# A change to a kernel

A Trainium2 kernel in Tile. Each change is traced through the code before it is run; then its result is given, and at the end why.

## The inputs

From the reference program:

~~~python
D_MODEL = 2048
BATCH = 1
SEQ = 256
DEPTH = 1
MIX_WIDTH = D_MODEL // 2
N_BRANCHES = 3
EPS = 1e-6
CHUNK = 128
GM_WIDTH = MIX_WIDTH
GM_GROUP_CH = 128
GM_GROUPS = GM_WIDTH // GM_GROUP_CH
S5_WIDTH = MIX_WIDTH
S5_GROUP_CH = 16
S5_GROUPS = S5_WIDTH // S5_GROUP_CH
S5_STATE = 64
DT_MIN = 1e-3
DT_MAX = 1e-1
SB_WIDTH = MIX_WIDTH
SB_HEAD_DIM = 128
SB_HEADS = SB_WIDTH // SB_HEAD_DIM
SB_BLOCK = 128
PROJ_COLS = 2 * GM_WIDTH + S5_WIDTH + 3 * SB_WIDTH + N_BRANCHES * D_MODEL
D_FF = 4 * D_MODEL
CHUNK_2 = 64
D_A = 768
K_A = 31
POOL_WINDOWS = (2, 4, 8, 16)
N_POOL_GROUPS = 4
POOL_GROUP = 128
D_B = N_POOL_GROUPS * POOL_GROUP
D_C = 768
K_C = 3
D_IN = 2 * D_A + D_B + 3 * D_C
N_BRANCH = 3
D_FF_2 = 4 * D_MODEL
_first_inputs = second_inputs
_narrow_inputs = second_inputs
_drawn_inputs = setup_inputs
def setup_inputs(seed=0):
    out = dict(first_inputs(seed))
    for name, value in second_inputs(seed + 1).items():
        if name != "x":
            out[name + "_2"] = value
    return out
def setup_inputs(seed=0):
    import zlib
    import numpy as np
    out = dict(_drawn_inputs(seed))
    spreads = {}
    factors = {'gm_norm_g': 3.339,
     's5_lambda_re': 64.0,
     's5_lambda_im': 30.184,
     's5_log_dt': 30.168,
     's5_b_re': 42.136,
     's5_b_im': 42.216,
     's5_c_re': 41.984,
     's5_c_im': 41.72,
     's5_b_glu': 29.852}
    for name, (base, spread) in spreads.items():
        noise = np.random.default_rng([zlib.crc32(name.encode()), seed]).standard_normal(out[name].shape)
        drawn = base * np.exp(spread * noise) if base else spread * noise
        out[name] = __import__('jax').numpy.asarray(drawn.astype(out[name].dtype))
    for name, factor in factors.items():
        out[name] = (out[name] * factor).astype(out[name].dtype)
    return out
~~~

## The kernel

This version passes the check below. Parts that the changes do not touch are left out, as marked.

~~~python
import math
from contextlib import ExitStack
import numpy as np
import concourse.bass as bass
import concourse.tile as tile
from concourse import mybir
from concourse._compat import with_exitstack
F32 = mybir.dt.float32
F32R = mybir.dt.float32r
I32 = mybir.dt.int32
AF = mybir.ActivationFunctionType
ALU = mybir.AluOpType
PSUM = bass.MemoryType.PSUM
P = 128
T = 256
D = 2048
EPS = 1e-6
WIDE = ("gg", "ao", "bo", "co", "s5", "q", "k", "v", "wo", "mi", "mo", "o2", "up", "dn")
DEBUG = True
KT = D // P
SLOTS = 8
UW = SLOTS * P
UNIT_NS = SLOTS * 325
VEC = [
    ("g1", 16), ("b_gate", 48), ("gm_g", 8), ("lre", 32), ("lim", 32), ("ldt", 32),
    ("s5_d", 8), ("b_glu", 8), ("g2", 16), ("gf", 16), ("gmix", 16), ("b_gate2", 48),
    ("b_glu2", 12), ("wdwa", 186), ("bdwa", 6), ("lng", 6), ("lnb", 6), ("pscale", 4),
    ("wdwc", 18), ("gmlp", 16), ("gfin", 16),
]
VOFF = {}
_o = 0
for _n, _w in VEC:
    VOFF[_n] = _o
    _o += _w
VECW = _o
CST = [("ident", 128), ("tri", 128), ("ones", 128), ("mask", 384), ("causal", 128), ("poolr", 64)]
COFF = {}
_o = 0
for _n, _w in CST:
    COFF[_n] = _o
    _o += _w
CSTW = _o
POOL_W = (2, 4, 8, 16)
def plan():
    units = []
    def full(arr, col, key, kt=KT, k0=0):
        s = [(arr, k0 + k, col, key) for k in range(kt)]
        for i in range(0, kt, SLOTS):
            units.append(s[i:i + SLOTS])
    for m in range(8):
        full("w_in", 16 + m, ("s5", m))
    for m in range(8):
        full("w_in", 8 + m, ("gv", m))
    for h in range(8):
        full("w_in", 24 + h, ("q", h))
        full("w_in", 32 + h, ("k", h))
        full("w_in", 40 + h, ("v", h))
    for m in range(8):
        full("w_in", m, ("gu", m))
    def gate(n, m):
        full("w_in", 48 + 16 * n + m, ("ga%d" % n, m))
    for m in range(2):
        gate(0, m)
        gate(2, m)
    for m in range(16):
        if m >= 1 and m + 1 < 16:
            gate(0, m + 1)
            gate(2, m + 1)
        full("br0", m, ("br0", m), 8)
        full("br2", m, ("br2", m), 8)
    for m in range(3):
        gate(1, m)
    for m in range(8):
        full("w_glu", m, ("glu", m), 8)
    for m in range(16):
        if m >= 3:
            gate(1, m)
        full("br1", m, ("br1", m), 8)
    for m in range(16):
        full("w_out", m, ("wo", m))
    for f in range(2):
        for m in range(32):
            full("w_mlp_in", 32 * f + m, ("mi%d" % f, m))
        for m in range(16):
            full("w_mlp_out", m, ("mo%d" % f, m), 32, 32 * f)
    for j in range(6):
        full("w_in_2", 6 + j, ("zg", j))
        full("w_in_2", j, ("zv", j))
    for j in range(6):
        full("w_in_2", 22 + j, ("gc", j))
        full("w_in_2", 28 + j, ("xv", j))
        full("w_in_2", 16 + j, ("gb", j))
    for j in range(4):
        full("w_in_2", 12 + j, ("zb", j))
    flat = []
    def more(arr, col, key, kt):
        flat.extend((arr, k, col, key) for k in range(kt))
    def gates2(m):
        more("w_gate_2", 16 + m, ("gg1", m), KT)
        more("w_gate_2", 32 + m, ("gg2", m), KT)
    gates2(0)
    for m in range(16):
        if m + 1 < 16:
            gates2(m + 1)
        more("b_out", m, ("bo", m), 4)
        more("c_out", m, ("co", m), 6)
    more("w_gate_2", 0, ("gg0", 0), KT)
    for m in range(16):
        if m + 1 < 16:
            more("w_gate_2", m + 1, ("gg0", m + 1), KT)
        more("a_out", m, ("ao", m), 6)
    units += [flat[i:i + SLOTS] for i in range(0, len(flat), SLOTS)]
    for m in range(16):
        full("w_o_2", m, ("o2", m))
    for f in range(2):
        for m in range(32):
            full("w_up_2", 32 * f + m, ("up%d" % f, m))
        for m in range(16):
            full("w_down_2", m, ("dn%d" % f, m), 32, 32 * f)
    return units
def wide(key):
    return key[0][:2] in WIDE
class Body:
    def __init__(self, ctx, tc, wts, xT, vec, cst, bcmp, bpad, cpad, gmw, gmb, wgrp, out):
        self.ctx, self.tc, self.nc = ctx, tc, tc.nc
        self.wts, self.xT, self.vecd, self.cstd = wts, xT, vec, cst
        self.bcmp, self.bpad, self.cpad, self.gmw, self.gmb, self.wgrpd, self.out = bcmp, bpad, cpad, gmw, gmb, wgrp, out
        self.units = plan()
        self.vcost, self.acost, self.vlast = 0.0, 0.0, None
        self.late = []
        self.bgs = []
        self.n = 0
        self.pending = []
        self.names = 0
    def nm(self, s):
        self.names += 1
        return "%s_%d" % (s, self.names)
    def vadd(self, out, rate, fixed, *ins):
        n = 1
        for d in out.shape[1:]:
            n *= d
        self.vcost += n * rate + fixed
        if any(not isinstance(a, float) and a.tensor.name == self.vlast for a in ins):
            self.vcost += 125
        self.vlast = out.tensor.name
    def tt(self, out, a, b, op):
        self.nc.vector.tensor_tensor(out=out, in0=a, in1=b, op=op)
        self.vadd(out, 1.04, 70, a, b)
    def mul(self, out, a, b):
        self.tt(out, a, b, ALU.mult)
    def add(self, out, a, b):
        self.tt(out, a, b, ALU.add)
    def sub(self, out, a, b):
        self.tt(out, a, b, ALU.subtract)
    def ts(self, out, a, s1, op0, s2=None, op1=None):
        if op1 is None:
            self.nc.vector.tensor_scalar(out, a, s1, None, op0=op0)
        else:
            self.nc.vector.tensor_scalar(out, a, s1, s2, op0=op0, op1=op1)
        self.vadd(out, 0.52, 130, a)
    def stt(self, out, a, s, b, op0, op1):
        self.nc.vector.scalar_tensor_tensor(out=out, in0=a, scalar=s, in1=b, op0=op0, op1=op1)
        self.vadd(out, 1.04, 130, a, b)
    def aadd(self, out, fixed):
        n = 1
        for d in out.shape[1:]:
            n *= d
        self.acost += n * 0.83 + fixed
    def act(self, out, in_, func, **kw):
        self.nc.scalar.activation(out=out, in_=in_, func=func, **kw)
        self.aadd(out, 200 + 95 * sum(not isinstance(v, float) for v in kw.values()))
    def cp(self, out, in_):
        self.nc.scalar.copy(out, in_)
        self.aadd(out, 100)
    def mm(self, out, lhsT, rhs, start=True, stop=True):
        self.nc.tensor.matmul(out, lhsT, rhs, start=start, stop=stop)
    def tp(self, out, in_):
        self.nc.tensor.transpose(out, in_, self.C("ident"))
    def V(self, name, i=0, w=1):
        o = VOFF[name] + i
        return self.vec[:, o:o + w]
    def C(self, name):
        o = COFF[name]
        return self.cst[:, o:o + dict(CST)[name]]
    def b1(self, nm="b1"):
        if nm in ("zg", "pl", "va", "lo") and self.phlb is not None:
            return self.pc.tile([P, T], F32, tag="b1b", name=self.nm(nm), bufs=10)
        return self.pb1.tile([P, T], F32, tag="b1", name=self.nm(nm), bufs=self.nb1)
    def take(self, what, n=1):
        while self.free[what] < n:
            yield 1
        self.free[what] -= n
    def give(self, what, n=1):
        self.free[what] += n
    def bps(self):
        yield from self.take("bg")
        return self.pps.tile([P, 512], F32, tag="bg", name=self.nm("bg"), bufs=4)
    def hl(self, which="hl"):
        pool, n = (self.phl, self.nhl) if which == "hl" else (self.phlb, 16)
        return pool.tile([P, 2 * T], F32R, tag=which, name=self.nm(which), bufs=n)
    def hl_parts(self, v, which="hl", scale=None):
        t = self.hl(which)
        hi, lo = t[:, 0:T], t[:, T:2 * T]
        if scale is None:
            self.cp(hi, v)
            return t, lambda: self.sub(lo, v, hi.bitcast(F32))
        self.act(hi, v, AF.Copy, scale=scale)
        return t, lambda: self.stt(lo, v, scale, hi.bitcast(F32), ALU.mult, ALU.subtract)
    def to_hl(self, v, which="hl", scale=None):
        t, low = self.hl_parts(v, which, scale)
        self.late.append(low)
        return t
    def hl_gen(self, v, which="hl", scale=None):
        t, low = self.hl_parts(v, which, scale)
        yield 1
        low()
        return t
    def spawn(self, gen, last=False):
        self.bgs.append([gen, 0, last])
        self.bgs.sort(key=lambda e: e[2])
    def run_bg(self, credit, acredit=1e9, force=False, only=None):
        v0, a0 = self.vcost, self.acost
        for e in list(self.bgs):
            if only is not None and e[2] != only:
                continue
            while force or (e[1] <= self.n and self.vcost - v0 < credit and self.acost - a0 < acredit):
                try:
                    r = next(e[0])
                except StopIteration:
                    self.bgs.remove(e)
                    break
                if r:
                    e[1] = self.n + r
                    break
        return self.vcost - v0, self.acost - a0
    def need(self, d, k):
        i = 0
        while k not in d:
            if i == 0 and DEBUG:
                print("forced", k, "at unit", self.n)
            i += 1
            assert i < 2000, k
            self.run_bg(0, force=True, only=False if i < 300 else None)
        return d[k]
    def tokens(self, *src):
        ps = yield from self.bps()
        for i, x in enumerate(src):
            for h in range(2):
                self.mm(ps[:, 2 * i + h:2 * i + h + 1], x[:, 128 * h:128 * h + 128], self.C("ones")[:, 0:1])
        return ps[:, 0:2 * len(src)]
    def warm(self, func):
        t = self.ptk.tile([P, 4], F32, tag="warm", name=self.nm("wm"), bufs=1)
        self.nc.vector.memset(t, 1.0)
        self.act(t, t, func)
    def tok(self, n=2):
        return self.ptk.tile([P, 4], F32, tag="tk", name=self.nm("tk"), bufs=12)[:, 0:n]
    def rsqrt(self, v):
        t, y = self.tok(), self.tok()
        self.act(t, v, AF.Sqrt)
        yield 0
        self.nc.vector.reciprocal(y, t)
        self.vcost += 100
        for _ in range(2):
            self.mul(t, y, y)
            self.stt(t, t, -0.5, v, ALU.mult, ALU.mult)
            self.stt(y, t, 1.5, y, ALU.add, ALU.mult)
        return y
    def spread(self, y):
        ps = yield from self.bps()
        for h in range(2):
            self.mm(ps[:, 128 * h:128 * h + 128], y[:, h:h + 1].to_broadcast([P, P]), self.C("ident"))
        return ps[:, 0:T]
    def spread_sb(self, y, nm):
        ps = yield from self.spread(y)
        yield 1
        r = self.b1(nm)
        self.cp(r, ps)
        self.give("bg")
        return r
    def rstd(self, src, n, nm="r"):
        ps = yield from self.tokens(src)
        yield 1
        v = self.tok()
        self.ts(v, ps, 1.0 / n, ALU.mult, EPS, ALU.add)
        self.give("bg")
        y = yield from self.rsqrt(v)
        yield 1
        r = yield from self.spread_sb(y, nm)
        return r
    def ss_feed(self, key, v, first, scale=None):
        kw = {} if scale is None else {"scale": scale}
        if first:
            self.SS[key] = self.b1("ss")
            self.act(self.SS[key], v, AF.Square, **kw)
        else:
            t = self.b1("sq")
            self.act(t, v, AF.Square, **kw)
            self.late.append(lambda: self.add(self.SS[key], self.SS[key], t))
    def norm_gen(self, key, n=D):
        if key != "x":
            yield 1
        self.R[key] = yield from self.rstd(self.SS[key], n)
    def load(self, n):
        if n >= len(self.units):
            return
        t = self.pw.tile([P, UW], F32, tag="raw", name=self.nm("raw"), bufs=4)
        self.nc.sync.dma_start(out=t, in_=self.wts[n])
        self.raws[n] = t
    def split_hi(self, n):
        if n >= len(self.units):
            return
        raw = self.raws[n]
        hi = self.pw.tile([P, UW], F32R, tag="hi", name=self.nm("hi"), bufs=3)
        lo = self.pw.tile([P, UW], F32R, tag="lo", name=self.nm("lo"), bufs=3)
        self.nc.scalar.copy(hi, raw)
        self.w[n] = (hi, lo)
    def split_lo(self, n):
        if n >= len(self.units):
            return
        hi, lo = self.w[n]
        self.nc.vector.tensor_tensor(out=lo, in0=self.raws.pop(n), in1=hi.bitcast(F32), op=ALU.subtract)
        self.vlast = None
    def split(self, n):
        self.split_hi(n)
        self.split_lo(n)
    def matmuls(self, n):
        hi, lo = self.w.pop(n)
        for s, (_, k, _, key) in enumerate(self.units[n]):
            if key not in self.ps:
                self.ps[key] = [self.pps.tile([P, 2 * T], F32, tag="mm", name=self.nm("mm"), bufs=4), 0]
            ps, done = self.ps[key]
            total = self.total[key]
            x = self.rhs(key, k)
            wh, wl = hi[:, s * P:(s + 1) * P], lo[:, s * P:(s + 1) * P]
            last = done == total - 1
            if wide(key):
                self.mm(ps, wh, x, start=(done == 0), stop=False)
                self.mm(ps[:, T:2 * T], wl, x[:, 0:T], start=False, stop=last)
            else:
                self.mm(ps[:, 0:T], wh, x[:, 0:T], start=(done == 0), stop=False)
                self.mm(ps[:, 0:T], wh, x[:, T:2 * T], start=False, stop=False)
                self.mm(ps[:, 0:T], wl, x[:, 0:T], start=False, stop=last)
            self.ps[key][1] = done + 1
            if done == total - 1:
                self.pending.append((key, ps))
                del self.ps[key]
    def rhs(self, key, k):
        g = key[0]
        if g in ("s5", "q", "k", "v", "gv", "gu", "ga0", "ga1", "ga2"):
            return self.h1[k]
        if g == "br0":
            return self.need(self.ya, k)
        if g == "br2":
            return self.need(self.yc, k)
        if g == "br1":
            return self.yb[k]
        if g == "glu":
            return self.need(self.g5h, k)
        if g in ("wo", "o2"):
            return self.mg[k]
        if g[:2] in ("mi", "up"):
            return self.h2[k]
        if g[:2] in ("mo", "dn"):
            return self.ff[k % 32]
        if g in ("zg", "zv", "gc", "xv", "gb", "zb", "gg0", "gg1", "gg2"):
            return self.h3[k]
        return self.need({"ao": self.za, "bo": self.zb, "co": self.zc}[g], k)
    def take_low(self, key, ps):
        if not wide(key) or key[0][:2] in ("mo", "dn", "wo", "o2"):
            return None
        t = self.b1("lo")
        self.cp(t, ps[:, T:2 * T])
        return t
    def evac(self, key, ps, low):
        g, m = key
        if low is not None:
            self.add(low, low, ps[:, 0:T])
            ps = low
        elif not wide(key):
            ps = ps[:, 0:T]
        getattr(self, "ev_" + g.rstrip("0123456789") if g not in ("s5", "o2") else "ev_" + g)(g, m, ps)
    def scale_ready(self, key):
        g = key[0]
        if g in ("s5", "q", "k", "v", "gv", "gu", "ga0", "ga1", "ga2"):
            return "x" in self.R
        if g[:2] in ("mi", "up"):
            return {"mi": "h2", "up": "h4"}[g[:2]] in self.R
        if g[0] == "z" or g[:2] in ("gc", "xv", "gb", "gg"):
            return "h3" in self.R
        return True
    def scaled(self, ps, r, nm):
        t = self.b1(nm)
        self.mul(t, ps, self.need(self.R, r))
        return t
    def add_both(self, x, ps):
        self.add(x, x, ps[:, 0:T])
        self.add(x, x, ps[:, T:2 * T])
    def ev_s5(self, g, m, ps):
        r = self.need(self.R, "x")
        self.mul(self.u5[:, m].rearrange("p (i c) -> p c i", c=64), ps.rearrange("p (c i) -> p c i", i=4),
                 r.rearrange("p (c i) -> p c i", i=4))
        self.s5_ready = m + 1
    def ev_q(self, g, m, ps):
        self.qkv[g, m] = self.scaled(ps, "x", "q")
    ev_k = ev_q
    def ev_v(self, g, m, ps):
        self.ev_q(g, m, ps)
        self.spawn(self.attention(m))
    def ev_gv(self, g, m, ps):
        t = self.gv[m] = self.scaled(ps, "x", "gv")
        self.act(t, t, AF.Gelu_apprx_tanh)
        self.ss_feed("gm", t, m == 0)
        if m == 7:
            self.spawn(self.gmlp())
    def ev_gu(self, g, m, ps):
        t = self.scaled(ps, "x", "gu")
        self.act(t, t, AF.Gelu_apprx_tanh)
        self.gu[m] = t
    def ev_ga(self, g, m, ps):
        t = self.scaled(ps, "x", "sg")
        self.act(t, t, AF.Sigmoid, bias=self.V("b_gate", 16 * int(g[2]) + m))
        self.sg[g[2], m] = t
    def ev_br(self, g, m, ps):
        t = self.sg.pop((g[2], m))
        self.mul(t, t, ps)
        if g == "br0":
            self.pm[m] = t
        elif g == "br2":
            self.add(self.pm[m], self.pm[m], t)
            if m == 15:
                self.br_done = True
        else:
            if m == 0:
                self.phase2()
            p = self.pm.pop(m)
            self.add(t, t, p)
            self.mg[m] = self.to_hl(t, "hlb")
    def ev_glu(self, g, m, ps):
        t = self.b1("glu")
        self.act(t, ps, AF.Sigmoid, bias=self.V("b_glu", m))
        y = self.b1("yb")
        self.mul(y.rearrange("p (c i) -> p i c", i=4), t.rearrange("p (i c) -> p i c", c=64),
                 self.u5[:, m].rearrange("p (i c) -> p i c", c=64))
        self.yb[m] = self.to_hl(y)
    def prefetch_x(self, m):
        if m % 4:
            return
        t = self.pc.tile([P, 4, T], F32, tag="x1", name=self.nm("x1"), bufs=4)
        self.nc.gpsimd.dma_start(out=t, in_=self.xT[:, m:m + 4, :])
        for j in range(4):
            self.x1[m + j] = t[:, j]
        self.x1g[m // 4] = t
    def ev_wo(self, g, m, ps):
        x = self.x1[m]
        self.add_both(x, ps)
        self.h2[m] = self.to_hl(x, "hl", self.V("g2", m))
        self.ss_feed("h2", x, m == 0)
        if m == 15:
            self.spawn(self.norm_gen("h2"))
    def ff_feed(self, r, m, ps):
        t = self.b1("ff")
        self.stt(t, ps, 0.0, self.need(self.R, r), ALU.max, ALU.mult)
        self.act(t, t, AF.Square)
        self.ff[m] = self.to_hl(t, "hl" if m < 16 else "hlb")
    def ev_mi(self, g, m, ps):
        self.ff_feed("h2", m, ps)
    def ev_mo(self, g, m, ps):
        x = self.x1[m]
        self.add_both(x, ps)
        if g == "mo1":
            self.h3[m] = self.to_hl(x, "hl", self.gfm[:, m:m + 1])
            self.ss_feed("n1", x, m == 0)
            self.ss_feed("n2", x, m == 0, self.V("gf", m))
            if m == 15:
                self.spawn(self.norm_mid())
    def norm_mid(self):
        yield 1
        ps = yield from self.tokens(self.SS["n1"], self.SS["n2"])
        yield 1
        va, vb = self.tok(), self.tok()
        self.ts(va, ps[:, 0:2], 1.0 / D, ALU.mult, EPS, ALU.add)
        self.ts(vb, va, EPS, ALU.mult)
        self.stt(vb, ps[:, 2:4], 1.0 / D, vb, ALU.mult, ALU.add)
        self.give("bg")
        rb = yield from self.rsqrt(vb)
        yield 1
        self.R["h3"] = yield from self.spread_sb(rb, "rb")
        ra = yield from self.rsqrt(va)
        yield 1
        ra = yield from self.spread_sb(ra, "ra")
        for m in range(16):
            x = self.x1[m]
            self.stt(x, x, self.V("gf", m), ra, ALU.mult, ALU.mult)
            yield 0
        self.y_ready[0] = True
    def ev_zg(self, g, m, ps):
        t = self.scaled(ps, "h3", "zg")
        self.act(t, t, AF.Sigmoid, bias=self.V("b_glu2", 6 + m))
        self.sg["z", m] = t
    def ev_zv(self, g, m, ps):
        t = self.scaled(ps, "h3", "zv")
        u = self.pad("ua", 30)
        self.stt(u[:, 30:30 + T], t, self.V("b_glu2", m), self.sg.pop(("z", m)), ALU.add, ALU.mult)
        self.spawn(self.conv_a(m, u), True)
    def pad(self, nm, w):
        t = self.pc.tile([P, 30 + T], F32, tag="pad", name=self.nm(nm), bufs=8)
        self.nc.gpsimd.memset(t[:, 0:w], 0.0)
        return t
    def conv_a(self, j, u):
        a = self.b1("va")
        self.ts(a, u[:, 0:T], self.V("wdwa", 31 * j), ALU.mult, self.V("bdwa", j), ALU.add)
        yield 0
        for k in range(1, 31):
            self.stt(a, u[:, k:k + T], self.V("wdwa", 31 * j + k), a, ALU.mult, ALU.add)
            yield 0
        self.va[j] = a
        if len(self.va) == 6:
            self.spawn(self.lnorm())
    def lnorm(self):
        s = self.b1("s")
        self.add(s, self.va[0], self.va[1])
        for j in range(2, 6):
            self.add(s, s, self.va[j])
            yield 0
        yield 2
        ps = yield from self.tokens(s)
        yield 1
        mu = self.tok()
        self.ts(mu, ps, 1.0 / 768, ALU.mult)
        self.give("bg")
        yield 1
        mu = yield from self.spread_sb(mu, "mu")
        yield 1
        for j in range(6):
            self.sub(self.va[j], self.va[j], mu)
            yield 0
        for j in range(6):
            t = self.b1("sq")
            self.act(t, self.va[j], AF.Square)
            yield 1
            if j:
                self.add(s, s, t)
            else:
                s = t
        yield 2
        r = yield from self.rstd(s, 768)
        yield 1
        for j in range(6):
            self.mul(self.va[j], self.va[j], r)
            yield 0
            if j % 2:
                self.spawn(self.silu(j - 1))
                self.spawn(self.silu(j))
    def silu(self, j):
        yield 1
        v, t, y = self.va[j], self.b1("t"), self.b1("y")
        self.act(t, v, AF.Sigmoid, scale=self.V("lng", j), bias=self.V("lnb", j))
        self.ts(y, v, self.V("lng", j), ALU.mult, self.V("lnb", j), ALU.add)
        yield 1
        self.mul(y, y, t)
        yield 1
        self.za[j] = yield from self.hl_gen(y)
    def ev_gc(self, g, m, ps):
        self.sg[g, m] = self.scaled(ps, "h3", "gc")
    def ev_xv(self, g, m, ps):
        t = self.scaled(ps, "h3", "xv")
        u = self.pad("uc", 2)
        self.mul(u[:, 2:2 + T], t, self.sg.pop(("gc", m)))
        self.sg["uc", m] = u
    def ev_gb(self, g, m, ps):
        t = self.scaled(ps, "h3", "gb")
        self.spawn(self.conv_c(m, self.sg.pop(("uc", m)), t))
    def conv_c(self, j, u, gb):
        a = self.b1("vc")
        self.ts(a, u[:, 0:T], self.V("wdwc", 3 * j), ALU.mult)
        for k in (1, 2):
            self.stt(a, u[:, k:k + T], self.V("wdwc", 3 * j + k), a, ALU.mult, ALU.add)
        yield 0
        self.mul(a, a, gb)
        self.zc[j] = yield from self.hl_gen(a)
    def ev_zb(self, g, m, ps):
        u = self.pad("ub", 16)
        self.mul(u[:, 16:16 + T], ps, self.need(self.R, "h3"))
        self.spawn(self.pool_b(m, u))
    def pool_b(self, j, u):
        w = POOL_W[j]
        cur, step = u, 1
        while step < w:
            nxt = self.pc.tile([P, 30 + T], F32, tag="pad", name=self.nm("pl"), bufs=8)
            lo = 2 * step - 1
            self.add(nxt[:, lo:16 + T], cur[:, lo:16 + T], cur[:, lo - step:16 + T - step])
            cur, step = nxt, 2 * step
            yield 0
        s = cur[:, 16:16 + T]
        self.mul(s[:, 0:16], s[:, 0:16], self.C("poolr")[:, 16 * j:16 * j + 16])
        t = self.b1("pl")
        self.stt(t, s, 1.0 / w, u[:, 16:16 + T], ALU.mult, ALU.subtract)
        yield 2
        ps = (yield from self.bps())[:, 0:T]
        self.mm(ps, self.wgrp[:, j, :], t)
        yield 1
        self.zb[j] = yield from self.hl_gen(ps, "hl", self.V("pscale", j))
        self.give("bg")
    def ev_gg(self, g, m, ps):
        t = self.scaled(ps, "h3", "gg")
        self.act(t, t, AF.Sigmoid, bias=self.V("b_gate2", 16 * int(g[2]) + m))
        self.sg[g[2], m] = t
    def ev_bo(self, g, m, ps):
        t = self.sg.pop(("1", m))
        self.mul(t, t, ps)
        self.pm[m] = t
    def ev_co(self, g, m, ps):
        t = self.sg.pop(("2", m))
        self.mul(t, t, ps)
        self.add(self.pm[m], self.pm[m], t)
    def ev_ao(self, g, m, ps):
        t = self.sg.pop(("0", m))
        self.mul(t, t, ps)
        self.add(t, t, self.pm.pop(m))
        self.mg[m] = self.to_hl(t, "hlb")
    def ev_o2(self, g, m, ps):
        self.need(self.y_ready, 0)
        x = self.x1[m]
        self.add_both(x, ps)
        self.h2[m] = self.to_hl(x, "hl", self.V("gmlp", m))
        self.ss_feed("h4", x, m == 0)
        if m == 15:
            self.spawn(self.norm_gen("h4"))
    def ev_up(self, g, m, ps):
        self.ff_feed("h4", m, ps)
    def ev_dn(self, g, m, ps):
        x = self.x1[m]
        self.add_both(x, ps)
        if g == "dn1":
            self.ss_feed("fin", x, m == 0)
            if m == 0:
                self.warm(AF.Sqrt)
            self.act(x, x, AF.Copy, scale=self.V("gfin", m))
            if m == 15:
                self.spawn(self.final())
    def final(self):
        ps = yield from self.tokens(self.SS["fin"])
        v = self.tok()
        self.ts(v, ps, 1.0 / D, ALU.mult, EPS, ALU.add)
        y = yield from self.rsqrt(v)
        ps = yield from self.spread(y)
        r = self.b1("r")
        self.cp(r, ps)
        sent = 0
        for m in range(16):
            x = self.x1[m]
            if m % 3 == 2:
                self.nc.gpsimd.tensor_tensor(out=x, in0=x, in1=r, op=ALU.mult)
            else:
                self.mul(x, x, ps)
            if m in (0, 1, 3, 7, 11, 15):
                q = self.nc.scalar if m in (1, 7, 15) else self.nc.sync
                q.dma_start(out=self.out[:, sent:m + 1, :], in_=self.x1g[m // 4][:, sent % 4:m % 4 + 1, :])
                sent = m + 1
    def attention(self, h):
        q, k, v = (self.qkv.pop((g, h)) for g in "qkv")
        yield from self.take("at", 3)
        zp = yield from self.bps()
# ... lines 664 to 669 left out
        def at(nm):
            return self.pa.tile([P, 384], F32, tag="at", name=self.nm(nm), bufs=6)
# ... lines 672 to 706 left out
    def gmlp(self):
        while not self.us_done:
            yield 1
        wb = self.pa.tile([P, 2, 8, 128], F32, tag="gu", name="gmw", bufs=1)
# ... lines 711 to 723 left out
    def gm_pair(self, i, w, b):
# ... lines 725 to 731 left out
        vs = self.pa.tile([P, 512], F32, tag="wt", name=self.nm("gms"), bufs=2)
# ... lines 733 to 740 left out
        ts = []
# ... lines 742 to 770 left out
    def s5_tables(self):
        st = self.pa.tile([P, 10, 32], F32, tag="st", name="st", bufs=1)
        sti = self.pa.tile([P, 32], I32, tag="sti", name="sti", bufs=1)
        self.AR = self.pa.tile([P, 11, 32], F32, tag="AR", name="AR", bufs=1)
        self.AI = self.pa.tile([P, 11, 2, 32], F32, tag="AI", name="AI", bufs=1)
        self.K = self.pa.tile([P, 2, 32], F32, tag="K", name="K", bufs=1)
# ... lines 777 to 806 left out
        AR, AI = self.AR, self.AI
# ... lines 808 to 813 left out
        are, aim = AR[:, 0, :], AI[:, 0, 1, :]
# ... lines 815 to 844 left out
    def s5(self):
        yield from self.s5_tables()
        AR, AI, u5 = self.AR, self.AI, self.u5
        kb = [self.pa.tile([P, 3, P], F32, tag="kb", name=self.nm("kb"), bufs=2) for _ in range(2)]
        for t in kb:
            self.nc.gpsimd.memset(t, 0.0)
        def T(i):
            return self.pa.tile([P, 512], F32, tag="T%d" % i, name=self.nm("T"), bufs=1)
        E, US = None, None
# ... lines 854 to 866 left out
        for half in range(2):
            ts = slice(16 * half, 16 * half + 16)
            AB = self.pa.tile([P, 2, 16, 4, 16], F32, tag="AB", name=self.nm("AB"), bufs=1)
            Bc = self.pa.tile([P, 2, 16, 16], F32, tag="Cq", name=self.nm("Bc"), bufs=1)
# ... lines 871 to 882 left out
            if half == 0:
# ... lines 884 to 886 left out
                US = self.pa.tile([P, 16, 2, 64], F32, tag="gu", name="US", bufs=1)
# ... lines 888 to 895 left out
                E = self.pa.tile([P, 2, 32, 65], F32, tag="S", name="E", bufs=1)
# ... lines 897 to 899 left out
            for j in range(5):
# ... lines 901 to 910 left out
                if j < 4:
                    yield from self.take("wt")
                    W = self.pa.tile([P, 512], F32, tag="wt", name=self.nm("wt"), bufs=2)
# ... lines 914 to 925 left out
        V = E[:, :, :, 1:65].rearrange("p r t (b j) -> p r t b j", j=8)
# ... lines 927 to 947 left out
        for qd in range(4):
            sl = slice(8 * qd, 8 * qd + 8)
            C = self.pa.tile([P, 2, 8, 32], F32, tag="Cq", name=self.nm("Cq"), bufs=1)
            B = self.pa.tile([P, 2, 8, 32], F32, tag="Bq", name=self.nm("Bq"), bufs=1)
            self.nc.gpsimd.dma_start(out=C, in_=self.cpad[:, qd])
            self.nc.gpsimd.dma_start(out=B, in_=self.bpad[:, qd])
            CA = self.pa.tile([P, 4, 2, 8, 32], F32, tag="AB", name=self.nm("CA"), bufs=1)
# ... lines 955 to 990 left out
            for bl in range(2):
# ... lines 992 to 1000 left out
                for ri in range(2):
                    for i in range(3):
                        for q in range(4):
                            self.mm(ps[pp[q], 64 * i:64 * i + 64], CA[:, i + 1, ri, 4 * bl + q, :],
                                    E[:, ri, 4 * m + q, 0:64], False, ri == 1 and i == 2)
                yield 1
                self.stt(u5[:, m], u5[:, m], self.V("s5_d", m), ps, ALU.mult, ALU.add)
# ... lines 1008 to 1013 left out
        lows = []
        for m in range(8):
            t, low = self.hl_parts(u5[:, m])
            lows.append((m, t, low))
        yield 1
        for m, t, low in lows:
            low()
            self.g5h[m] = t
            yield 0
    def phase2(self):
        while self.bgs:
            self.run_bg(0, force=True)
        self.ctx_a.close()
        self.phlb = self.ctx.enter_context(self.tc.tile_pool(name="hlb", bufs=1))
        self.pc = self.ctx.enter_context(self.tc.tile_pool(name="pc", bufs=1))
        self.wgrp = self.pc.tile([P, 4, 128], F32, tag="wgrp", name="wgrp", bufs=1)
        self.nc.gpsimd.dma_start(out=self.wgrp, in_=self.wgrpd)
        self.gfm = self.pc.tile([P, 16], F32, tag="gfm", name="gfm", bufs=1)
        self.mul(self.gfm, self.V("gf", 0, 16), self.V("gmix", 0, 16))
    def start(self):
        nc = self.nc
        xs = self.pa.tile([P, 16, T], F32, tag="S", name="xs", bufs=1)
        nc.scalar.dma_start(out=self.vec[:, 0:16], in_=self.vecd[:, 0:16])
        self.warm(AF.Sqrt)
        for i in range(4):
            nc.sync.dma_start(out=xs[:, 4 * i:4 * i + 4, :], in_=self.xT[:, 4 * i:4 * i + 4, :])
            if i in (0, 2):
                self.load(i // 2)
        for i in range(2, 4):
            self.load(i)
        nc.sync.dma_start(out=self.vec[:, 16:], in_=self.vecd[:, 16:])
        nc.sync.dma_start(out=self.cst, in_=self.cstd)
        self.h1 = {}
        ss = [self.pa.tile([P, 4, T], F32, tag=g, name=self.nm("sq"), bufs=1) for g in ("gu", "AB")]
        ss += [self.u5[:, 0:4], self.u5[:, 4:8]]
        def feed(i):
            for k in range(4 * i, 4 * i + 4):
                self.h1[k], low = self.hl_parts(xs[:, k, :], "hl", self.V("g1", k))
                low()
        def square(i):
            self.act(ss[i], xs[:, 4 * i:4 * i + 4, :], AF.Square)
        feed(0)
        self.split(0)
        feed(1)
        feed(2)
        self.split(1)
        feed(3)
        def gen():
            for i in range(4):
                square(i)
            yield 1
            self.add(ss[0], ss[0], ss[1])
            self.add(ss[2], ss[2], ss[3])
            s = ss[0]
            self.add(s, s, ss[2])
            self.add(s[:, 0:2], s[:, 0:2], s[:, 2:4])
            self.SS["x"] = self.b1("ss")
            self.add(self.SS["x"], s[:, 0, :], s[:, 1, :])
            yield 2
            yield from self.norm_gen("x")
            self.spawn(self.s5(), True)
        self.spawn(gen())
    def run(self):
        ctx, tc, nc = self.ctx, self.tc, self.nc
        self.nb1, self.nhl = 27, 32
        cp = ctx.enter_context(tc.tile_pool(name="const", bufs=1))
        self.pw = ctx.enter_context(tc.tile_pool(name="w", bufs=1))
        self.pb1 = ctx.enter_context(tc.tile_pool(name="b1", bufs=1))
        self.phl = ctx.enter_context(tc.tile_pool(name="hl", bufs=1))
        self.ptk = ctx.enter_context(tc.tile_pool(name="tk", bufs=1))
        self.pps = ctx.enter_context(tc.tile_pool(name="ps", bufs=1, space=PSUM))
        self.ctx_a = ExitStack()
        self.phlb = None
        self.pa = self.ctx_a.enter_context(tc.tile_pool(name="pa", bufs=1))
        self.u5 = self.pa.tile([P, 8, T], F32, tag="u5", name="u5", bufs=1)
        self.vec = cp.tile([P, VECW], F32, name="vec")
        self.cst = cp.tile([P, CSTW], F32, name="cst")
        self.raws, self.w, self.ps = {}, {}, {}
        self.R, self.SS = {}, {}
        self.free = {"bg": 4, "at": 6, "wt": 2}
        self.total = {}
        for u in self.units:
            for s in u:
                self.total[s[3]] = self.total.get(s[3], 0) + 1
        for d in ("qkv", "gv", "gu", "sg", "pm", "ya", "yb", "yc", "g5h", "mg", "x1", "x1g", "h2",
                  "h3", "ff", "va", "za", "zb", "zc", "y_ready"):
            setattr(self, d, {})
        self.s5_ready = 0
        self.us_done = False
        self.br_done = False
        N = len(self.units)
        first = {}
        for i, u in enumerate(self.units):
            first.setdefault(u[0][3], i)
        with tc.manual_schedule():
            self.start()
            self.load(4)
            self.load(5)
            credit = acredit = 0.0
            for n in range(N):
                self.n = n
                self.load(n + 6)
                v0, a0 = self.vcost, self.acost
                ready = []
                while self.pending and (self.scale_ready(self.pending[0][0]) or len(self.pending) >= 3):
                    key, ps = self.pending.pop(0)
                    ready.append((key, ps, self.take_low(key, ps)))
                self.split_hi(n + 2)
                for e in ready:
                    self.evac(*e)
                self.split_lo(n + 2)
                late, self.late = self.late, []
                for f in late:
                    f()
                if n + 4 < N:
                    k = self.units[n + 4][0][3]
                    if k[0] == "wo" and first[k] == n + 4:
                        self.prefetch_x(k[1])
                self.matmuls(n)
                credit = min(credit + UNIT_NS - 1135 - (self.vcost - v0), 3000.0)
                acredit = min(acredit + UNIT_NS - 950 - (self.acost - a0), 3000.0)
                if credit > 0 and acredit > 0:
                    v, a = self.run_bg(credit, acredit)
                    credit, acredit = credit - v, acredit - a
            self.n = N
            for key, ps in self.pending:
                self.evac(key, ps, self.take_low(key, ps))
            for f in self.late:
                f()
            while self.bgs:
                self.n += 1
                self.run_bg(1e9)
@with_exitstack
def tile_kernel(ctx, tc, *aps):
    Body(ctx, tc, *aps).run()
def _pcol(a):
    return np.asarray(a).reshape(-1, P).T
def _layout(i):
    f = np.float32
    g = lambda n: np.asarray(i[n])
    W = {
        "w_in": g("w_in")[0], "br0": g("w_branch")[0, 0], "br1": g("w_branch")[0, 1], "br2": g("w_branch")[0, 2],
        "w_glu": g("s5_w_glu")[0], "w_out": g("w_out")[0], "w_mlp_in": g("w_mlp_in")[0],
        "w_mlp_out": g("w_mlp_out")[0], "w_in_2": g("w_in_2")[0], "w_gate_2": g("w_gate_2")[0],
# ... lines 1158 to 1160 left out
    units = plan()
    wts = np.empty((len(units), P, UW), f)
    for n, u in enumerate(units):
        for s, (a, k, m, _) in enumerate(u):
            wts[n, :, s * P:(s + 1) * P] = W[a][k * P:(k + 1) * P, m * P:(m + 1) * P]
    xT = np.ascontiguousarray(g("x")[0].reshape(T, KT, P).transpose(2, 1, 0))
    def states(a):
        return a.reshape(32, 2, 64).transpose(1, 2, 0).reshape(P, 32)
    ldt = np.repeat(g("s5_log_dt")[0][:, None], 64, axis=1)
    cols = {
        "g1": _pcol(g("norm1_g")), "b_gate": _pcol(g("b_gate")), "gm_g": _pcol(g("gm_norm_g")),
# ... lines 1172 to 1175 left out
        "wdwa": g("w_dw_a_2")[0].reshape(31, 6, P).transpose(2, 1, 0).reshape(P, 186),
        "bdwa": _pcol(g("b_dw_a_2")), "lng": _pcol(g("ln_g_a_2")), "lnb": _pcol(g("ln_b_a_2")),
        "pscale": _pcol(g("pool_scale_2")),
        "wdwc": g("w_dw_c_2")[0].reshape(3, 6, P).transpose(2, 1, 0).reshape(P, 18),
        "gmlp": _pcol(g("g_mlp_2")), "gfin": _pcol(g("g_final_2")),
    }
    vec = np.concatenate([cols[n] for n, _ in VEC], axis=1)
    s = np.arange(P)
    upper = (s[:, None] < s[None, :]).astype(f)
    poolr = np.ones((4, 16), f)
    for j, w in enumerate(POOL_W):
        poolr[j] = w / np.minimum(np.arange(1, 17), w).astype(f)
    cc = {
        "ident": np.eye(P, dtype=f), "tri": upper.T, "ones": np.ones((P, P), f),
        "mask": np.concatenate([upper, np.ones((P, P), f), upper], axis=1),
        "causal": (s[:, None] <= s[None, :]).astype(f),
        "poolr": np.broadcast_to(poolr.reshape(1, 64), (P, 64)),
    }
    cst = np.concatenate([cc[n] for n, _ in CST], axis=1)
    def pad(w):
        o = np.zeros((2, 64, 4, 2, 8, 2, 16), f)
        for gg in range(2):
            o[gg, :, :, :, :, gg] = w[gg]
        return o.reshape(P, 4, 2, 8, 32)
    bs = np.stack([g("s5_b_re")[0], g("s5_b_im")[0]]).reshape(2, 32, 2, 64, 16).transpose(2, 3, 0, 1, 4)
    cs = np.stack([g("s5_c_re")[0], g("s5_c_im")[0]]).reshape(2, 32, 2, 16, 64).transpose(2, 4, 0, 1, 3)
    quarters = lambda w: w.reshape(2, 64, 2, 4, 8, 16).transpose(0, 1, 3, 2, 4, 5)
    bcmp = bs.reshape(P, 2, 2, 16, 16).transpose(0, 2, 1, 3, 4)
    bpad, cpad = pad(quarters(bs)), pad(quarters(cs))
    return [
        ("wts", wts), ("xT", xT), ("vec", vec), ("cst", cst), ("bcmp", bcmp), ("bpad", bpad), ("cpad", cpad),
        ("gmw", g("gm_w_s")[0].transpose(2, 0, 1)), ("gmb", g("gm_b_s")[0]),
        ("wgrp", g("w_pool_grp_2")[0].transpose(1, 0, 2)),
    ]
def kernel(**inputs):
# ... lines 1211 to 1214 left out
    for name, a in _layout(inputs):
        a = np.ascontiguousarray(a)
        arrays["in_" + name] = a
        args.append(nc.dram_tensor("in_" + name, a.shape, mybir.dt.from_np(a.dtype), kind="ExternalInput").ap())
    args.append(nc.dram_tensor("out_0", (P, KT, T), F32, kind="ExternalOutput").ap())
# ... lines 1220 to 1225 left out
~~~

## The check

Each version is built for the chip and then run in the instruction-level simulator with its race detector on. The run must end, and the outputs must be finite and agree with the reference within bounds. A version can fail by a data race, a semaphore race, a deadlock, NaN or inf, wrong values, a read of memory that it has not written, or a refusal by the build. The simulator fills memory that was never written with NaN and refuses most reads of bytes that still belong to an earlier tile. Tile gives a tile its slot at its first write; tiles of one tag take their slots in the order in which the code first writes them, while other ready work may be reordered; a deadlock over slots is found when the kernel is built. The race detector takes semaphore waits and drains, with what follows from them, as order. Queue order serves between TensorE's matmuls and transposes, except in the row-tile case below; on another engine it does not order a compute instruction's write after an earlier compute instruction's read, whatever the distance. It also counts as data races, when nothing orders them, two engines on one PSUM bank and 32-partition quadrant, reads included; two matmuls from different row tiles of one tiling mode into one bank and quadrant; and two Pool instructions in which different Q7 cores both read or both write the same 16 partitions, the cores being counted from each operand's start partition. A wait on an engine's compute instruction covers its earlier compute instructions. Most reads of SBUF or PSUM bytes last written under another tensor's name are refused, padding included.

## Change 1, to the kernel above

~~~diff
--- before.py
+++ after.py
@@ -15,8 +15,8 @@
 T = 256
 D = 2048
 EPS = 1e-6
-WIDE = ("gg", "ao", "bo", "co", "s5", "q", "k", "v", "wo", "mi", "mo", "o2", "up", "dn")
-DEBUG = True
+WIDE = ("zg", "zv", "zb", "gg", "ao", "bo", "co", "s5", "q", "k", "v", "wo", "mi", "mo", "o2", "up", "dn")
+SHORT = ("s5", "zv", "zb", "ao", "bo", "co", "br0", "br1", "br2", "glu")
 KT = D // P
 SLOTS = 8
 UW = SLOTS * P
@@ -47,8 +47,10 @@
         s = [(arr, k0 + k, col, key) for k in range(kt)]
         for i in range(0, kt, SLOTS):
             units.append(s[i:i + SLOTS])
-    for m in range(8):
-        full("w_in", 16 + m, ("s5", m))
+    for b in range(0, 8, 4):
+        for k0 in (0, 8):
+            for m in range(b, b + 4):
+                full("w_in", 16 + m, ("s5", m), 8, k0)
     for m in range(8):
         full("w_in", 8 + m, ("gv", m))
     for h in range(8):
@@ -236,8 +238,6 @@
     def need(self, d, k):
         i = 0
         while k not in d:
-            if i == 0 and DEBUG:
-                print("forced", k, "at unit", self.n)
             i += 1
             assert i < 2000, k
             self.run_bg(0, force=True, only=False if i < 300 else None)
@@ -368,11 +368,12 @@
     def take_low(self, key, ps):
         if not wide(key) or key[0][:2] in ("mo", "dn", "wo", "o2"):
             return None
-        t = self.b1("lo")
+        t = self.b1("zg" if key[0] == "zg" else "lo" if key[0] in SHORT else "b1")
         self.cp(t, ps[:, T:2 * T])
         return t
     def evac(self, key, ps, low):
         g, m = key
+        self.low = low
         if low is not None:
             self.add(low, low, ps[:, 0:T])
             ps = low
@@ -389,7 +390,7 @@
             return "h3" in self.R
         return True
     def scaled(self, ps, r, nm):
-        t = self.b1(nm)
+        t = self.b1(nm) if self.low is None else self.low
         self.mul(t, ps, self.need(self.R, r))
         return t
     def add_both(self, x, ps):
@@ -553,13 +554,13 @@
                 self.spawn(self.silu(j))
     def silu(self, j):
         yield 1
-        v, t, y = self.va[j], self.b1("t"), self.b1("y")
+        v, t = self.va[j], self.b1("t")
         self.act(t, v, AF.Sigmoid, scale=self.V("lng", j), bias=self.V("lnb", j))
-        self.ts(y, v, self.V("lng", j), ALU.mult, self.V("lnb", j), ALU.add)
-        yield 1
-        self.mul(y, y, t)
-        yield 1
-        self.za[j] = yield from self.hl_gen(y)
+        self.ts(v, v, self.V("lng", j), ALU.mult, self.V("lnb", j), ALU.add)
+        yield 1
+        self.mul(v, v, t)
+        yield 1
+        self.za[j] = yield from self.hl_gen(v)
     def ev_gc(self, g, m, ps):
         self.sg[g, m] = self.scaled(ps, "h3", "gc")
     def ev_xv(self, g, m, ps):
@@ -1035,15 +1036,14 @@
         xs = self.pa.tile([P, 16, T], F32, tag="S", name="xs", bufs=1)
         nc.scalar.dma_start(out=self.vec[:, 0:16], in_=self.vecd[:, 0:16])
         self.warm(AF.Sqrt)
-        for i in range(4):
-            nc.sync.dma_start(out=xs[:, 4 * i:4 * i + 4, :], in_=self.xT[:, 4 * i:4 * i + 4, :])
-            if i in (0, 2):
-                self.load(i // 2)
-        for i in range(2, 4):
-            self.load(i)
-        nc.sync.dma_start(out=self.vec[:, 16:], in_=self.vecd[:, 16:])
-        nc.sync.dma_start(out=self.cst, in_=self.cstd)
         self.h1 = {}
+        for what in ("x", 0, "x", 1, "x", 2, "x", 3):
+            if what == "x":
+                i = len(self.h1)
+                nc.sync.dma_start(out=xs[:, 4 * i:4 * i + 4, :], in_=self.xT[:, 4 * i:4 * i + 4, :])
+                self.h1[i] = None
+            else:
+                self.load(what)
         ss = [self.pa.tile([P, 4, T], F32, tag=g, name=self.nm("sq"), bufs=1) for g in ("gu", "AB")]
         ss += [self.u5[:, 0:4], self.u5[:, 4:8]]
         def feed(i):
@@ -1055,24 +1055,27 @@
         feed(0)
         self.split(0)
         feed(1)
-        feed(2)
         self.split(1)
-        feed(3)
-        def gen():
-            for i in range(4):
-                square(i)
-            yield 1
+        def early():
+            feed(3)
+            square(0)
+            square(1)
+        def middle():
+            square(2)
+            square(3)
             self.add(ss[0], ss[0], ss[1])
             self.add(ss[2], ss[2], ss[3])
+        def total():
             s = ss[0]
             self.add(s, s, ss[2])
             self.add(s[:, 0:2], s[:, 0:2], s[:, 2:4])
             self.SS["x"] = self.b1("ss")
             self.add(self.SS["x"], s[:, 0, :], s[:, 1, :])
-            yield 2
+            self.spawn(gen())
+        def gen():
             yield from self.norm_gen("x")
             self.spawn(self.s5(), True)
-        self.spawn(gen())
+        self.hooks = {0: lambda: feed(2), 1: early, 2: middle, 3: total}
     def run(self):
         ctx, tc, nc = self.ctx, self.tc, self.nc
         self.nb1, self.nhl = 27, 32
@@ -1108,6 +1111,8 @@
         with tc.manual_schedule():
             self.start()
             self.load(4)
+            nc.sync.dma_start(out=self.cst, in_=self.cstd)
+            nc.sync.dma_start(out=self.vec[:, 16:], in_=self.vecd[:, 16:])
             self.load(5)
             credit = acredit = 0.0
             for n in range(N):
@@ -1129,6 +1134,8 @@
                     k = self.units[n + 4][0][3]
                     if k[0] == "wo" and first[k] == n + 4:
                         self.prefetch_x(k[1])
+                if n in self.hooks:
+                    self.hooks.pop(n)()
                 self.matmuls(n)
                 credit = min(credit + UNIT_NS - 1135 - (self.vcost - v0), 3000.0)
                 acredit = min(acredit + UNIT_NS - 950 - (self.acost - a0), 3000.0)
~~~

### Trace

1. The hunks in order.
 - `WIDE` gains zg, zv, zb; `SHORT` appears; `DEBUG` and its print go.
 - `plan()` emits the s5 units in two blocks of four columns, first K-half then second (PSUM tag `mm`).
 - `take_low` picks its name by `SHORT` (tags `b1`, `b1b`); `evac` records `self.low`; `scaled` multiplies in place on it.
 - `silu` works in place on `va[j]`.
 - `start` reorders the x and weight DMAs; feeds 2 and 3, the squares and the sums become hooks 0 to 3 (tags `S`, `gu`, `AB`, tile `u5`).
 - `cst` and `vec[:, 16:]` load between `load(4)` and `load(5)`; the unit loop calls hooks before `matmuls(n)`.

2. Plan. `full("w_in", 16 + m, ("s5", m), 8, k0)` makes one unit of eight slots with k = k0..k0+7. Units 0-3 are s5 0-3 with k 0-7, units 4-7 the same columns with k 8-15, units 8-11 and 12-15 the same for columns 4-7. There are still 16 units, the total per key is still 16, and `_layout` iterates `plan()` itself with each slot's own k, so weights and code agree. `first` is consulted only for "wo".

3. Do interleaved groups share a bank? Each `self.ps[key]` is `[P, 2 * T]` F32, 2 KiB, one bank. `start=(done == 0)` uses the count kept across units, so unit 4 resumes with done = 8 and no start. The PSUM page says a first matmul clears written-bits over its own bank and quadrants only; four open groups in four banks do not touch each other.

4. Do the four `mm` slots jam? Units 0-3 take all four. s5_0 completes in unit 4, s5_1 in 5, s5_2 in 6. At n = 7 the pending list has length 3, so s5_0 is popped even if R is missing, and `need(self.R, "x")` forces it. Unit 7 completes s5_3; at n = 8 R exists and columns 1, 2, 3 all leave before `matmuls(8)` asks for a bank. At n = 13, 14, 15, 16 columns 4 to 7 leave in the same way, ahead of gv0 at unit 16. With four `bg` banks the total is eight. No jam.

5. Can the forced `need` finish? Hook 3 runs `total()` at n = 3, which spawns `gen`; its first action is `norm_gen("x")`. At n = 7 that generator is in `self.bgs` with last False, so the forced run reaches it. It needs `SS["x"]` (hook 3) and `C("ones")`. `self.R[key]` is set before `gen` spawns `s5`.

6. Is h1 there in time? `self.h1[i] = None` for i = 0..3 is only a counter; `feed(0)` and `feed(1)` overwrite 0-3 and add 4-7 in `start`. Hook 0 adds 8-11 and hook 1 adds 12-15, each before its unit's matmuls. Unit 0 reads k 0-7, unit 4 reads 8-15. Every entry is a tile when `rhs` returns it.

7. Squares. `ss[0]` and `ss[1]` (tags gu, AB) are written in hook 1 and last read in hooks 3 and 2. `US`, the gmlp tile and the later `AB` tiles are first written by generators that start after `gen`, so after hook 3. `ss[2]`, `ss[3]` are slices of `u5`, written in hook 2 and last read in hooks 3 and 2; `ev_s5` first writes `u5` at n = 5 or later, since s5_0 is pending only after unit 4. `xs` is last read in hook 2; `E` on tag S comes later.

8. Sync queue: x0, raw0, x1, raw1, x2, raw2, x3, raw3, raw4, cst, vec, raw5, raw6. raw4 waits for `split(0)`, and raw5 for `split(1)`; both splits are in `start` and read only raw tiles and their own `hi` tiles. Does anything ahead of them read cst or `vec[:, 16:]`? Feeds 0 and 1 use `V("g1")`, columns 0-15, loaded on the scalar queue. raw6 waits for `split(2)` at n = 0, which needs neither late tensor. So no ring, and the first `C(...)` read is in `tokens`, emitted after the load.

9. The wide z path. `wide` gives ps[:, 0:T] = wh·xhi + nothing else, ps[:, T:2T] = wh·xlo + wl·xhi; `take_low` copies the upper half and `evac` adds the lower half: the same three products as before. `scaled` then does low = low · R, both in SBUF at partition 0. For keys without a low, `self.low` is None, so gv, gu, ga, gc, xv, gb still allocate. `need` inside `scaled` runs generators, none of which calls `evac`, so `self.low` cannot be swapped; it is in any case read before `need`.

10. Does any kept tile now sit in too short a pool? "zg" goes to `b1b`, as before; q, k, v, gg go to `b1` and take one tile instead of two. mi and up lows move to `b1`, where those phases hold little else.
 `b1b` has 10 slots: six `va`, a zb low, and `pl` tiles. The worst case is 6 + 1 + 3 = 10 while the fourth zb is evacuated; ao/bo/co lows follow once `rhs` has forced the pools they need. gg lows no longer use it, so it is lighter than before there.

11. `silu` in place. ACT reads v for the sigmoid, then VectorE overwrites v, multiplies by t, and `hl_gen` splits it. The cross-engine overwrite is tracked by Tile. `lnorm` has issued its last multiply of `va[j]` before spawning `silu(j)`, so nobody reads the old v.

12. Tag `pad`, 8 slots: could slower background work overfill it? Each zg and zv evacuation costs one more VectorE add, about 0.9 µs per four units, taken from the credit. A `conv_a` is about 31 × 0.52 = 16 µs. Over 24 units about 23 µs remain, some of it spent by `norm_mid`, so between zero and one `conv_a` has finished when gc starts: up to six ua pads. xv0 comes four units later and xv1 six after that; by then one has ended, which gives about 5 + 2. At zb about four ua, a ub and two chain tiles make 7, and a suspended `pool_b` could bring 8. The estimate stays within 8, though narrowly, and `pool_b` is partly left out.

13. `b1` with 27 slots in the first half: `s5` starts a unit later; hooks drive the ACT credit to about -3300 by n = 2. `gmlp` waits on `us_done`, so gv tiles live slightly longer, but 48 attention units follow and the q, k, v path holds one tile fewer each time. The left-out parts of `attention` and `gmlp` prevent an exact sum. Another use of `DEBUG` in unseen lines cannot be ruled out either; the printed lines show none.

14. Weighing: the arithmetic, ordering and PSUM use close. The riskiest new access is the four open s5 groups holding every `mm` bank, closed by `len(self.pending) >= 3` with the forced `need` at n = 7. The remaining risk is a slot deadlock in `pad` or `b1` from the shifted background timing. The forecast is that the version passes.

Verdict before the run: it passes the check (chance of passing: 77 in 100).

### Result

The version passed the check.

## Why change 1 passed

A near version deadlocked:

~~~text
DeadlockException: Deadlock detected!
Tile y_3314_21079 (needed by I-21081, InstTensorScalarPtr from kernel.py::162) is waiting for a slot of tag 'b1' of pool 'b1' (bufs=27); all of that tag's slots are held by b1_2911_18726, b1_2932_18845, b1_2959_19012, b1_2982_19153, b1_3005_19294, b1_3028_19435, b1_3055_19602, b1_3078_19743, b1_3102_19885, b1_3124_20025, b1_3151_20192, b1_3174_20333, b1_3198_20473, b1_3224_20615, b1_3257_20793, b1_3285_20945, b1_3294_21003, rb_2595_16778, t_3305_21062, t_3307_21066, t_3309_21070, t_3311_21074, t_3313_21078, y_3306_21063, y_3308_21067, y_3310_21071, y_3312_21075.
[cut]
~~~

From that version to this one:

~~~diff
--- before.py
+++ after.py
@@ -16,7 +16,6 @@
 D = 2048
 EPS = 1e-6
-WIDE = ("zg","zv","zb","gc","xv", "gg", "ao", "bo", "co", "s5", "q", "k", "v", "wo", "mi", "mo", "o2", "up", "dn")
+WIDE = ("zg", "zv", "zb", "gg", "ao", "bo", "co", "s5", "q", "k", "v", "wo", "mi", "mo", "o2", "up", "dn")
 SHORT = ("s5", "zv", "zb", "ao", "bo", "co", "br0", "br1", "br2", "glu")
-DEBUG = True
 KT = D // P
 SLOTS = 8
@@ -240,6 +239,4 @@
         i = 0
         while k not in d:
-            if i == 0 and DEBUG:
-                print("forced", k, "at unit", self.n)
             i += 1
             assert i < 2000, k
@@ -558,11 +555,11 @@
     def silu(self, j):
         yield 1
-        v, t, y = self.va[j], self.b1("t"), self.b1("y")
+        v, t = self.va[j], self.b1("t")
         self.act(t, v, AF.Sigmoid, scale=self.V("lng", j), bias=self.V("lnb", j))
-        self.ts(y, v, self.V("lng", j), ALU.mult, self.V("lnb", j), ALU.add)
-        yield 1
-        self.mul(y, y, t)
-        yield 1
-        self.za[j] = yield from self.hl_gen(y)
+        self.ts(v, v, self.V("lng", j), ALU.mult, self.V("lnb", j), ALU.add)
+        yield 1
+        self.mul(v, v, t)
+        yield 1
+        self.za[j] = yield from self.hl_gen(v)
     def ev_gc(self, g, m, ps):
         self.sg[g, m] = self.scaled(ps, "h3", "gc")
~~~

The easiest place to break was tag `b1` (27 slots) while the six `silu` generators run. Each ends the segment that takes its tiles at a `yield 1`, so all six of these segments can be emitted before any later one frees a tile. The message shows this: holders are 17 `b1_` tiles, one `rb`, five `t` and four `y`, 27 in all, and the waiter is a fifth `y`, at an InstTensorScalarPtr, likely the `ts` in `silu`. The 17 are likely the sixteen `gg1` tiles, which are or become the `pm` tiles, and a `gg2` tile.

The near version took `self.b1("t"), self.b1("y")`: 18 + 12 = 30 slots. This version has `v, t = self.va[j], self.b1("t")` and works in place on `v`, which already sits in `b1b`: 18 + 6 = 24. The rule, with each engine's order fixed by `tc.manual_schedule()` as here: a tile cannot wait for a slot whose holders are released only by instructions written later on the same engine.

The kernel before the change also allocated `t` and `y`. Its silus likely ran earlier or less bunched, before `pm` filled; no run shows this. The near version's wide "gc" and "xv" add an ACT copy and a VectorE add each, which likely pushed the silus later; no run separates their removal from the in-place `silu`.

On a chip. No chip run of this version is shown, and a pass in the simulator leaves that open.

The trace in hindsight. The forecast was right. One statement is false: step 12 says that `pool_b` is partly left out, but it is printed whole. The trace did not count the place that mattered: step 11 closed `silu` on order alone, and step 10 counted `b1b` and the halved q, k, v tiles, not the six `t` tiles beside the `pm` tiles. Step 14 ranked the four open s5 banks first; that count holds, but the near failure lay in `b1`, which step 14 named only as remaining risk. Step 12 rested on a timing estimate, step 13 on left-out `attention` and `gmlp`; the pass settles those slot doubts and step 13's `DEBUG` doubt for this build.

To carry over. When a change shifts background timing in a kernel with fixed slots per tag, count the tiles of that tag held if every spawned generator has emitted the segment that takes its tiles and none the segment that frees them, and add the long-lived tiles.
